# A change to a kernel

A Trainium2 kernel in raw Bass. Each change is traced through the code before it is run; then its result is given, and at the end why.

## The inputs

From the reference program:

~~~python
D_MODEL = 1024
BATCH = 1
SEQ = 1024
DEPTH = 1
D_MIX = D_MODEL
D_POOL = D_MIX // 2
POOL_WINDOWS = (2, 4, 8, 16)
N_POOL_GROUPS = len(POOL_WINDOWS)
POOL_GROUP = D_POOL // N_POOL_GROUPS
HEAD_DIM = 64
D_ATTN = D_MIX - D_POOL
N_HEADS = D_ATTN // HEAD_DIM
N_KV_HEADS = 2
GQA_GROUP = N_HEADS // N_KV_HEADS
D_KV = N_KV_HEADS * HEAD_DIM
WINDOW = 128
BLOCK = 128
IN_WIDTHS = (D_POOL, D_POOL, D_ATTN, D_KV, D_KV, D_ATTN)
D_IN = sum(IN_WIDTHS)
EPS = 1e-6
NEG_INF = -1e30
ROPE_THETA = 10000.0
RMS_EPS = 1e-6
NEG_INF_2 = -1e30
MLA_HEADS = 8
MLA_Q_RANK = 256
MLA_KV_RANK = 128
MLA_NOPE_DIM = 64
MLA_ROPE_DIM = 32
MLA_V_DIM = 64
MLA_QK_DIM = MLA_NOPE_DIM + MLA_ROPE_DIM
MLA_WIDTH = MLA_HEADS * MLA_V_DIM
Q_BLOCK = 128
DIL_CONFIGS = ((128, 1), (512, 4), (2048, 16))
DIL_GROUPS = len(DIL_CONFIGS)
DIL_HEADS_PER_GROUP = 8
DIL_HEAD_DIM = 64
DIL_HEADS = DIL_GROUPS * DIL_HEADS_PER_GROUP
DIL_QKV_WIDTH = DIL_HEADS * DIL_HEAD_DIM
IN_WIDTH = sum(IN_SPLITS)
def setup_inputs(seed=0):
    out = dict(first_inputs(seed))
    for name, value in second_inputs(seed + 1).items():
        if name != "x":
            out[name + "_2"] = value
    return out
def setup_inputs(seed=0):
    import zlib
    import numpy as np
    out = dict(_drawn_inputs(seed))
    spreads = {}
    factors = {'attn_sinks': 6.001,
     'attn_norm_g_2': 8.0,
     'b_gate_2': 8.0,
     'mla_q_norm_g_2': 8.0,
     'mla_kv_norm_g_2': 8.0,
     'w_uq_2': 2.814,
     'final_norm_g_2': 2.667}
    for name, (base, spread) in spreads.items():
        noise = np.random.default_rng([zlib.crc32(name.encode()), seed]).standard_normal(out[name].shape)
        drawn = base * np.exp(spread * noise) if base else spread * noise
        out[name] = __import__('jax').numpy.asarray(drawn.astype(out[name].dtype))
    for name, factor in factors.items():
        out[name] = (out[name] * factor).astype(out[name].dtype)
    return out
~~~

## The kernel

This version passes the check below. Parts that the changes do not touch are left out, as marked.

~~~python
from contextlib import ExitStack
import concourse.bass as bass
import numpy as np
from concourse import mybir
F32 = mybir.dt.float32
F32R = mybir.dt.float32r
I32 = mybir.dt.int32
ALU = mybir.AluOpType
ACT = mybir.ActivationFunctionType
AX_X = mybir.AxisListType.X
P = 128
S = 1024
D = 1024
KT = D // P
TT = S // P
COLS = 512
# ... lines 17 to 20 left out
HD = 64
POOL_W = (2, 4, 8, 16)
PAD = 16
G = 4
# ... lines 25 to 27 left out
MLA_R = 32
# ... lines 29 to 35 left out
Q_SCALE = float(MLA_QK) ** -0.5
# ... lines 37 to 64 left out
        "c_inv": np.ascontiguousarray(inv, np.float32),
        "c_freq": np.ascontiguousarray(np.concatenate([f32, f16])[None, :], np.float32),
        "c_ident": np.eye(P, dtype=np.float32),
    }
def hybrid_blocks_kernel(nc, x, w_in, pool_w, pool_scale, attn_sinks, w_out, norm_pre, norm_post,
                         positions, attn_norm_g, w_in_2, b_gate, q_norm_g, kv_norm_g, w_uq, w_ukv,
                         w_o_mla, w_o_dil, w_out_2, final_norm_g,
                         c_swa, c_mask, c_inv, c_freq, c_ident, out):
    ctx = ExitStack()
# ... lines 74 to 87 stand in the diff
        "masked": (("swa_masked", 16), ("d_masked", 48)),
        "row_max": (("swa_max", 16), ("d_max", 48)),
        "exponentials": (("swa_exp", 64), ("d_exp", 192)),
        "probs_transposed": (("swa_T", 16), ("d_T", 48)),
# ... lines 92 to 98 stand in the diff
    for b in range(2):
        shared[f"x_tile_in{b}"] = ((f"x_back{b}", 64), (f"x1_back{b}", 64))
        shared[f"tile_out{b}"] = ((f"x1_out{b}", 64), (f"d_store{b}", 192))
    alias = {}
    for own, users in shared.items():
        base = 0
        for name, count in users:
            alias[name] = own, base
            base += count
    def sem(name):
        name = alias.get(name, (name, 0))[0]
        if name not in sems:
            sems[name] = ctx.enter_context(nc.semaphore(name))
        return sems[name]
    def after(name, count):
        return sem(name), alias.get(name, (name, 0))[1] + count
# ... lines 115 to 118 left out
    def panel(w, c0, n=COLS):
        return [(k, n, w[:, k:k + CHUNK_K, c0:c0 + n]) for k in range(0, KT, CHUNK_K)]
    off2 = np.cumsum([0, C_Q, C_KV, MLA_R, 512, DIL_QKV, DIL_QKV, DIL_QKV, 512, D, D]).tolist()
    o_c, _, _, o_zm, o_q, o_k, o_v, o_zd, o_gm, o_gd, _ = off2
    panels = []
    index = {}
    def add(name, chunks):
        index[name] = len(panels)
# ... lines 127 to 155 left out
    x1_d = nc.dram_tensor("x1_scr", [S, D], F32, kind="Internal").ap()
# ... lines 157 to 159 left out
    g_d = nc.dram_tensor("gate_scr", [2 * D, S], F32, kind="Internal").ap()
# ... lines 161 to 171 left out
    ps = ctx.enter_context(nc.psum_tensor("ps", [P, 8, COLS], F32))
    ident = sb("ident", [P, P])
    stage = sb("w_stage", [P, STAGE, CHUNK_K, COLS])
    wh = sb("w_hi", [P, 2, KT, COLS], F32R)
    wl = sb("w_lo", [P, 2, KT, COLS], F32R)
    small = sb("small", [P, 88])
    EPS_C = small[:, 87:88]
    spare_c = small[:, 86:87]
    ssq, rstd = small[:, 0:8], small[:, 8:16]
# ... lines 181 to 186 left out
    ssq2 = small[:, 72:80]
# ... lines 188 to 201 left out
    junk = sb("x_sq", [P, D], F32, s0)
# ... lines 203 to 228 left out
    ysq = sb("y_sq", [P, D], F32, s3)
# ... lines 230 to 316 left out
    Mh, Ml = (sb(f"mergedT_{x}", [P, KT, S], F32R, b3) for x in ("hi", "lo"))
# ... lines 318 to 325 left out
    xo = sb("block_out", [P, TT, D], F32, s12)
    osq = sb("block_out_sq", [P, COLS], F32, s12)
    fin = sb("final", [P, 2, D], F32, s12)
    gfin = sb("gain_final", [P, D], F32, s12)
# ... lines 330 to 407 left out
    for u_, (g_, kind, _) in enumerate(D_UNITS):
        last_use[index[f"{kind}{g_}"]] = "d_done", u_ + 1
# ... lines 410 to 429 left out
    first_chunk = {name: chunk_end[i] - len(panels[i]) for name, i in index.items()}
    x_tok = x[0].rearrange("(t p) d -> t p d", p=P)
    @block.sync
    def _(sp):
        def head_load(h):
            Q, K = (x_[:].bitcast(F32) for x_ in (heads_q[h % 2], heads_k[h % 2]))
            nope, rope = slice(HD * h, HD * h + HD), slice(16 * h, 16 * h + 16)
# ... lines 437 to 442 left out
            if h >= 2:
                sp.wait_ge(*after("m_scored", TT * (h - 1)))
            for dst, src in moves:
                sp.dma_start(dst, src).then_inc(sem(f"head_in{h % 2}"), 16)
        def values_load():
            rows = v_d.rearrange("(t p) c -> p t c", p=P)
            for half in range(2):
                ts = slice(4 * half, 4 * half + 4)
                sp.dma_start(V2[:, ts].rearrange("p t h a c -> p t (h a c)").bitcast(F32), rows[:, ts, :]).then_inc(sem("v_in"), 16)
        for t in (1, 3):
            sp.dma_start(xt[:, t, :], x_tok[t]).then_inc(sem(f"x_in{t}"), 16)
        sp.dma_start(ident[:], c_ident).then_inc(sem("ident_in"), 16)
        for r, m, vec in vectors:
            sp.dma_start(vec_rows[r:r + m, :], vec[0].rearrange("(k p) -> k p", p=P)).then_inc(sem("vectors_in"), 16)
        n = 0
        for chunks in panels:
            for k, cols, src in chunks:
                if n == first_chunk["od"] + 2:
                    for r in range(SLOTS):
                        sp.wait_ge(*after(f"stage_out{r}", stage_total[r]))
                    sp.wait_ge(*after("dg_done", TT))
                    values_load()
                    sp.wait_ge(*after("dg_spill", 64))
                    head_load(0)
                if n == first_chunk["om"] + 2:
                    sp.wait_ge(*after("g_done", 48))
# ... lines 469 to 474 left out
                if n >= STAGE:
                    sp.wait_ge(*after("w_split", n - STAGE + 1))
                sp.dma_start(stage[:, n % STAGE, :, 0:cols], src).then_inc(sem(f"w_landed{n % STAGE}"), 16)
                n += 1
                if n == STAGE:
                    for t in range(4, TT):
                        sp.dma_start(xt[:, t, :], x_tok[t]).then_inc(sem(f"x_in{t}"), 16)
                if n == STAGE + 2:
                    with nc.allow_non_contiguous_dma(reason="vectors of one value a partition"):
                        for dst, vec in consts:
                            sp.dma_start(dst, vec).then_inc(sem("const"), 16)
                if n == STAGE + 8:
                    sp.wait_ge(*after("x_T", 16))
# ... lines 488 to 493 stand in the diff
            hi, lo = (x_[:, j, :] for x_ in dil_halves[half])
            if low:
                pool.wait_ge(*after("dil_hi", 4 * half + j + 1))
                nc.gpsimd.tensor_tensor(lo, lo.bitcast(F32), hi.bitcast(F32), ALU.subtract).then_inc(sem("dil_lo"), 1)
            else:
                pool.wait_ge(*after(f"dil_in{half}", 32))
                nc.gpsimd.tensor_scalar(hi, hi.bitcast(F32), 1.0, 0.0, ALU.mult, ALU.add).then_inc(sem("dil_hi"), 1)
        def split_high(n, parts):
            pool.wait_ge(*after(f"w_landed{n % STAGE}", 16 * (n // STAGE + 1)))
            for raw_, hi_, _ in parts:
                last = nc.gpsimd.tensor_scalar(hi_, raw_, 1.0, 0.0, ALU.mult, ALU.add)
            last.then_inc(sem("w_high"), 1)
        def split_low(n, parts, end=True):
            pool.wait_ge(*after("w_high", n + 1))
            for raw_, hi_, lo_ in parts:
                last = nc.gpsimd.tensor_tensor(lo_, raw_, hi_.bitcast(F32), ALU.subtract)
            if end:
                last.then_inc(sem("w_split"), 1)
        def m_gate(b):
# ... lines 513 to 515 left out
            nc.gpsimd.tensor_tensor(dst, dst, zm[0:HD, b % 4, :], ALU.mult).then_inc(sem("m_out"), 1)
        def zero_rows(h):
            for i, (x_, r0) in enumerate(((heads_q[h], HD + MLA_R), (heads_k[h], HD))):
# ... lines 519 to 521 left out
        def mla_loop(n, parts):
            pool.wait_ge(*after("g_done", 48))
            zero_rows(1)
            pool.wait_ge(*after("heads_zeroed", 4))
            for k in range(n_t):
                pool.wait_ge(*after("m_recip", k + 1))
                nc.gpsimd.tensor_scalar(pm[k % 2][:], pm[k % 2][:], m_sum[:, k % 8:k % 8 + 1], 0.0,
                                        ALU.mult, ALU.add).then_inc(sem("m_normed"), 1)
# ... lines 530 to 544 left out
        for p, chunks in enumerate(panels):
            if p == index["om"]:
# ... lines 547 to 553 left out
            for ci, (k, cols, src) in enumerate(chunks):
                raw = stage[:, (n + ci) % STAGE, :, 0:cols]
                hi = wh[:, p % 2, k:k + CHUNK_K, 0:cols]
                lo = wl[:, p % 2, k:k + CHUNK_K, 0:cols]
                parts = [(raw, hi, lo)]
                if p == index["q"]:
# ... lines 560 to 562 left out
                if p == index["mla"] and ci < 2:
                    parts = []
                    for i in range(CHUNK_K):
                        heads = raw[:, i].rearrange("p (h c) -> p h c", c=MLA_QK)
                        parts.append((heads[:, :, 0:HD], *(w[:, p % 2, i, 256 * ci:256 * ci + 256].rearrange("p (h c) -> p h c", c=HD)
                                                           for w in (wh, wl))))
                        for a in range(2):
                            f0, c0 = HD + 16 * a, P * a + 64 * ci
                            parts.append((heads[:, :, f0:f0 + 16], *(w[:, p % 2, 2 + i, c0:c0 + 64].rearrange("p (h f) -> p h f", f=16)
                                                                     for w in (wh, wl))))
# ... lines 573 to 587 left out
    def _(pe):
        def panel_ready(name):
            pe.wait_ge(*after("w_split", chunk_end[index[name]]))
# ... lines 591 to 594 left out
        def three_passes(acc, pairs):
            m = None
            for i, (ah, al, bh, bl) in enumerate(pairs):
                for j, (a, b) in enumerate(((ah, bh), (ah, bl), (al, bh))):
                    m = pe.matmul(acc, a, b, start=(i == 0 and j == 0),
                                  stop=(i == len(pairs) - 1 and j == 2))
            return m
# ... lines 602 to 606 left out
        def tok_unit(name, acc, hh, hl, toks, cols=COLS):
            s = index[name] % 2
            return three_passes(acc, [(toks(hh, k), toks(hl, k), wh[:, s, k, 0:cols], wl[:, s, k, 0:cols])
                                      for k in range(KT)])
        def plain_cols(m):
            return lambda w, s, k: w[:, s, k, P * m:P * m + P]
        def plain_toks(t):
            return lambda h, k: h[:, k, P * t:P * t + P]
# ... lines 615 to 849 left out
                m.then_inc(sem("g_done"), 1)
# ... lines 851 to 900 left out
        def d_proj(slot):
# ... lines 902 to 904 left out
            toks = value_tiles(g)[t][1] if kind == "v" else group_toks(g, t)
# ... lines 906 to 949 left out
        def d_values(g, i):
# ... lines 951 to 953 left out
            if i == 0:
                pe.wait_ge(*after("d_read", D_UNITS.index((g, "q", 0))))
# ... lines 956 to 998 left out
        def m_scores(i):
# ... lines 1000 to 1009 left out
            for j, (a, b) in enumerate(passes):
# ... lines 1011 to 1025 left out
        def m_values(b, part):
# ... lines 1027 to 1036 left out
            for i, (a, p) in enumerate(ops):
# ... lines 1038 to 1040 left out
        def y2_unit(u):
# ... lines 1042 to 1052 left out
            elif u >= 8:
                pe.wait_ge(*after("y2_read", u - 7))
            s = index[name] % 2
            c = P * (m_ % 4)
            for k in range(4):
# ... lines 1058 to 1063 left out
                w_hi, w_lo = (w[:, s, 4 * (m_ // 4) + k, c:c + P] for w in (wh, wl))
                for j, (a, b) in enumerate(((w_hi, h_), (w_hi, l_), (w_lo, h_))):
                    m = pe.matmul(ps[:, u % 8, :], a, b, start=(k == 0 and j == 0), stop=(k == 3 and j == 2))
            m.then_inc(sem("y2_done"), 1)
# ... lines 1068 to 1076 left out
            if 5 <= j:
                m_values((j - 5) // 2, (j - 5) % 2)
            if 2 <= j < n_t + 2:
                m_transposes(j - 2)
        for u in range(5, 4 * KT):
            y2_unit(u)
        for half, name in enumerate(("p0", "p1")):
            panel_ready(name)
            for t in range(TT):
                u = TT * half + t
# ... lines 1087 to 1093 stand in the diff
            act.dma_start(xt[:, t, :], x_tok[t]).then_inc(sem(f"x_in{t}"), 16)
        act.wait_ge(*after("zeroed", 1))
        act.activation(spare_c, EPS_C, ACT.Sqrt, scale=1.0 / D, bias=EPS_C)
        def x_root(t):
            act.wait_ge(*after(f"x_in{t}", 16))
            act.activation(junk[:], xt[:, t, :], ACT.Square, accum_out=ssq[:, t:t + 1]).then_inc(sem("x_sq"), 1)
            act.wait_ge(*after("x_sq", t + 1))
            act.activation(rstd[:, t:t + 1], ssq[:, t:t + 1], ACT.Sqrt, scale=1.0 / D, bias=EPS_C).then_inc(sem("x_root"), 1)
        def x_hi(n, k):
            act.wait_ge(*after("x_T", n * KT + k + 1))
            act.activation(hTh[:, k, COLS * n:COLS * n + COLS], ps[:, 4 + k % 4, :], ACT.Copy,
                           scale=gain_pre[:, k:k + 1]).then_inc(sem("x_hi"), 1)
        def u_evac(u):
            n, g = divmod(u, 4)
            act.wait_ge(*after("u_done", u + 1))
            act.activation(uT[:, g, PAD + COLS * n:PAD + COLS * n + COLS], ps[:, u % 4, :],
                           ACT.Copy).then_inc(sem("u_evac"), 1)
# ... lines 1111 to 1113 left out
        for k in range(KT):
            x_hi(0, k)
        for t in range(4, TT):
            x_root(t)
        for k in range(4):
            x_hi(1, k)
        for g in range(4):
            u_evac(g)
            if g % 2:
                for k in (g + 3, g + 4):
                    x_hi(1, k)
        for u in range(4, 8):
            u_evac(u)
        for u in range(8):
            act.wait_ge(*after("pg_done", u + 1))
            if u >= 2:
                act.wait_ge(*after("pg_mul", u - 1))
            act.activation(sg1[:, u % 2, :], ps[:, u % 2, :], ACT.Silu).then_inc(sem("pg_evac"), 1)
        for g in range(4):
            act.wait_ge(*after("pg_mul", 2 * g + 2))
            act.dma_start(pool_d[P * g:P * g + P, :], pmT[:, g, :]).then_inc(sem("pool_spill"), 16)
        act.wait_ge(*after("pool_spill", 64))
# ... lines 1136 to 1138 left out
        for u in range(8):
            act.wait_ge(*after("qkv_done", u + 1))
            m, n = divmod(u, HALF)
            sl = slice(COLS * n, COLS * n + COLS)
            dst = (kT[:, sl], vT[:, sl])[m] if u < 4 else qT[:, u - 4, 0:COLS]
            act.activation(dst, ps[:, u % 4, :], ACT.Copy, scale=HD ** -0.5 if u >= 4 else 1.0).then_inc(sem("qkv_evac"), 1)
            if u == 4:
                act.wait_ge(*after("v1_T", 2))
                for half in range(2):
                    act.activation(v1[:, 4 * half:4 * half + 4, :], ps[:, 4 + half, :], ACT.Copy).then_inc(sem("v1_evac"), 1)
        def fill_evac(f):
            name, n = FILL[f // 4]
            sl = slice(COLS * n, COLS * n + COLS)
            act.wait_ge(*after("fill_done", f + 1))
            if name == "q":
                act.activation(qT[:, f % 4, sl], ps[:, 6 + f % 2, :], ACT.Copy, scale=HD ** -0.5).then_inc(sem("fill_evac"), 1)
# ... lines 1155 to 1159 left out
        def swa_pT(i):
# ... lines 1161 to 1165 left out
            if nb == 1:
                act.activation(pT[:, 0:8:2, :], src[:, 0:8:2, :], ACT.Copy).then_inc(sem("swa_pT"), 1)
            else:
                act.activation(pT[:], src, ACT.Copy).then_inc(sem("swa_pT"), 1)
# ... lines 1170 to 1174 left out
        def pool_hi(u):
            n, k = divmod(u, 4)
            act.wait_ge(*after(f"pool_back{u % 2}", 16 * (u // 2 + 1)))
            act.activation(mTh[:, k, COLS * n:COLS * n + COLS], pmR[:, u % 2, :], ACT.Copy).then_inc(sem("pool_hi"), 1)
        def attn_hi(t):
            act.wait_ge(*after("swa_aT", t + 1))
            tk = slice(P * t, P * t + P)
            act.activation(mTh[:, 4:, tk], aT[:, :, tk], ACT.Copy).then_inc(sem("attn_hi"), 1)
        for i in range(steps + 4):
            if i < steps:
# ... lines 1185 to 1187 left out
                for j in range(G):
                    h = G * hh + j
                    act.activation(pr[:, i % 2, j, 0:nk], pr[:, i % 2, j, 0:nk], ACT.Exp,
                                   bias=st[:, t % 2, 0, h:h + 1], accum_out=st[:, t % 2, 1, h:h + 1]).then_inc(sem("swa_exp"), 1)
# ... lines 1192 to 1204 left out
        act.dma_start(gpost[:], norm_post[0:1, :].to_broadcast([P, D])).then_inc(sem("gpost"), 16)
# ... lines 1206 to 1213 left out
        def x1_root(t):
            if t >= 1:
                act.wait_ge(*after("x1_sq", t))
            act.wait_ge(*after("y_sq", t + 1))
            act.activation(ysq[:], x1[:, t % 2, :], ACT.Square, accum_out=ssq2[:, t:t + 1]).then_inc(sem("x1_sq"), 1)
            act.wait_ge(*after("x1_sq", t + 1))
            act.activation(ssq2[:, t:t + 1], ssq2[:, t:t + 1], ACT.Sqrt, scale=1.0 / D, bias=EPS_C).then_inc(sem("x1_root"), 1)
        def x1_hi(n):
            for k in range(KT):
                u = n * KT + k
                act.wait_ge(*after("x1_T", u + 1))
                act.activation(h2h[:, k, COLS * n:COLS * n + COLS], ps[:, Y_BANKS[u % 4] + 1, :], ACT.Copy,
                               scale=gain_2[:, k:k + 1]).then_inc(sem("x1_hi"), 1)
        x_back(0)
        x_back(1)
        for t in range(TT):
            act.wait_ge(*after("y_done", t + 1))
            if t >= 1:
                act.wait_ge(*after("y_sq", t))
            if t >= 2:
                act.wait_ge(*after("x1_sq", t - 1))
            act.activation(ysq[:].rearrange("p (b c) -> p b c", b=2), ps[:, Y_BANKS[t % 4]:Y_BANKS[t % 4] + 2, :], ACT.Square,
                           accum_out=ssq[:, t:t + 1]).then_inc(sem("y_sq"), 1)
            act.wait_ge(*after("y_sq", t + 1))
            act.activation(rstd[:, t:t + 1], ssq[:, t:t + 1], ACT.Sqrt, scale=1.0 / D, bias=EPS_C).then_inc(sem("y_root"), 1)
# ... lines 1239 to 1266 left out
                act.activation(c_sq[:, 0:w], c_sb[:, t, c0:c0 + w], ACT.Square, accum_out=c_ss[:, i, t:t + 1]).then_inc(sem("c_sqd"), 1)
# ... lines 1268 to 1322 left out
        def prep_high(x):
# ... lines 1324 to 1329 left out
            scale = 1.0
# ... lines 1331 to 1335 left out
            if kind == "c" and n < 2:
                dst, src, scale = cqh[:, n, sl], bank, gain_q[:, n:n + 1]
            elif kind == "c" and n == 2:
                dst, src, scale = ckh[:, sl], bank, gain_kv
# ... lines 1340 to 1346 left out
            else:
                dst, src = stage_half(x, 0), bank
                if kind == "n":
                    scale = Q_SCALE
# ... lines 1351 to 1380 left out
        def d_exp(g, i):
# ... lines 1382 to 1385 left out
            for j in range(G):
                h = G * hh + j
                o = osb[:, t % 2, :]
                act.activation(prd[:, i % 2, j, 0:nk], prd[:, i % 2, j, 0:nk], ACT.Exp, bias=o[:, COLS + h:COLS + h + 1],
                               accum_out=o[:, COLS + H1 + h:COLS + H1 + h + 1]).then_inc(sem("d_exp"), 1)
        def d_pT(g, i):
# ... lines 1392 to 1399 left out
            elif blocks[0][1] < P:
                w = blocks[0][1]
                act.activation(pTd[0:w, 0:8:2, :], src[0:w, 0:8:2, :], ACT.Copy)
                act.activation(pTd[:, 1:8:2, :], src[:, 1:8:2, :], ACT.Copy).then_inc(sem("d_pT"), 1)
            else:
                act.activation(pTd[:], src, ACT.Copy).then_inc(sem("d_pT"), 1)
# ... lines 1406 to 1409 left out
        for slot in range(D_SLOTS):
            done = unit_before(slot)
            if done and done[3] == "v":
# ... lines 1413 to 1418 left out
                act.activation(vd[:, t, :], ps[:, u % 2, :], ACT.Copy).then_inc(sem("d_read"), 1)
# ... lines 1420 to 1459 left out
        def zm_load(b):
# ... lines 1461 to 1463 left out
            else:
                act.wait_ge(*after("g_done", 48))
# ... lines 1466 to 1477 left out
        def m_half(b):
# ... lines 1479 to 1481 left out
            act.activation(am[0:HD, b % 4, :], ps[HD:P, 6 + b % 2, 0:256], ACT.Copy).then_inc(sem("m_half"), 1)
        for j in range(n_t + 5):
            if j >= 7 and j % 2:
                m_half((j - 7) // 2)
            if 2 <= j < n_t + 2:
# ... lines 1487 to 1489 left out
                for half in range(2):
                    act.wait_ge(*after("m_T", 2 * k + half + 1))
                    act.activation(PTh[:, (k // 2) % 2, 4 * half:4 * half + 4, P * (k % 2):P * (k % 2) + P],
                                   ps[:, 4 + half, :].rearrange("p (j c) -> p j c", c=P), ACT.Copy).then_inc(sem("m_hi"), 1)
# ... lines 1494 to 1497 left out
            if j < n_t:
                act.wait_ge(*after("m_max", j + 1))
                act.activation(pm[j % 2][:].rearrange("p (b c) -> p b c", b=2), ps[:, 2 * (j % 2):2 * (j % 2) + 2, :], ACT.Exp,
                               bias=rstd[:, j % 8:j % 8 + 1], accum_out=m_sum[:, j % 8:j % 8 + 1]).then_inc(sem("m_exp"), 1)
# ... lines 1502 to 1520 left out
        def mixer_hi(x_):
            act.wait_ge(*after(f"mixer_in{x_ % 2}", 16 * (x_ // 2 + 1)))
            act.activation(ah[:, x_, :], raw[:, x_ % 2, :], ACT.Copy).then_inc(sem("mixers_hi"), 1)
        def gates_in(u):
            o, r = divmod(u, 2 * KT)
            n, m_ = divmod(r, KT)
            if u >= 4:
                act.wait_ge(*after("y2_read", u - 3))
            r0 = D * (1 - o) + P * m_
# ... lines 1530 to 1548 left out
        for u in range(2 * KT):
            n, m_ = divmod(u, KT)
            act.wait_ge(*after("merged", u + 1))
            act.activation(Mh[:, m_, COLS * n:COLS * n + COLS], yg[:], ACT.Copy).then_inc(sem("merged_hi"), 1)
            if u + 4 < 2 * KT:
                gates_in(2 * KT + u + 4)
        out_tok = out[0].rearrange("(t p) d -> t p d", p=P)
        act.wait_ge(*after("y2_done", 4 * KT))
        act.wait_ge(*after("merged_lo", 2 * KT))
        for t in range(TT):
            act.dma_start(xo[:, t, :], x1_tok[t]).then_inc(sem(f"x1_back{t}"), 16)
        act.dma_start(gfin[:], final_norm_g.rearrange("(a d) -> a d", a=1).to_broadcast([P, D])).then_inc(sem("gfin"), 16)
# ... lines 1561 to 1567 stand in the diff
                act.wait_ge(*after("o_sq", u))
            act.activation(osq[:], xo[:, t, COLS * half:COLS * half + COLS], ACT.Square,
                           accum_out=(ssq, ssq2)[half][:, t:t + 1]).then_inc(sem("o_sq"), 1)
            if half:
                act.wait_ge(*after("o_total", t + 1))
# ... lines 1573 to 1581 stand in the diff
        def in_turn(ins):
            ins.then_inc(sem("vector_step"), 1)
            turns_taken[0] += 1
            dve.wait_ge(sem("vector_step"), turns_taken[0])
        nc.vector.memset(EPS_C, EPS).then_inc(sem("zeroed"), 1)
        for g in range(4):
            nc.vector.memset(uT[:, g, 0:PAD], 0.0)
        for t in range(TT):
            dve.wait_ge(*after("x_root", t + 1))
            nc.vector.reciprocal(rstd[:, t:t + 1], rstd[:, t:t + 1]).then_inc(sem("x_rstd"), 1)
            dve.wait_ge(*after("x_rstd", t + 1))
            nc.vector.tensor_scalar(xt[:, t, :], xt[:, t, :], rstd[:, t:t + 1], None, ALU.mult).then_inc(sem("x_scaled"), 1)
# ... lines 1594 to 1597 left out
            if t in (3, TT - 1):
                for u in range(2 * (t - 3), 2 * (t - 3) + KT):
                    k, n = u % KT, u // KT
                    sl = slice(COLS * n, COLS * n + COLS)
                    dve.wait_ge(*after("x_hi", u + 1))
                    nc.vector.scalar_tensor_tensor(hTl[:, k, sl], ps[:, 4 + u % 4, :], gain_pre[:, k:k + 1],
                                                   hTh[:, k, sl].bitcast(F32), ALU.mult, ALU.subtract).then_inc(sem("x_evac"), 1)
# ... lines 1605 to 1608 left out
        in_turn(nc.vector.tensor_scalar(sinks_n, sinks_p, -1.0, None, ALU.mult))
        dve.wait_ge(*after("pool_c", 80))
        def pool_mul(u):
            g, n = divmod(u, 2)
            sl = slice(COLS * n, COLS * n + COLS)
            dve.wait_ge(*after("mix_done", u + 1))
            nc.vector.tensor_scalar(pmT[:, g, sl], ps[:, 4 + u % 2, :], pscale[:, g:g + 1], None,
                                    ALU.mult).then_inc(sem("mix_evac"), 1)
        def pool_finish(g):
            pool_mul(2 * g)
            pool_mul(2 * g + 1)
            for n in range(HALF):
                u = 2 * g + n
                sl = slice(COLS * n, COLS * n + COLS)
                dve.wait_ge(*after("pg_evac", u + 1))
                dve.wait_ge(*after("mix_evac", u + 1))
                nc.vector.tensor_tensor(pmT[:, g, sl], pmT[:, g, sl], sg1[:, u % 2, :], ALU.mult).then_inc(sem("pg_mul"), 1)
        for g, w in enumerate(POOL_W):
            dve.wait_ge(*after("u_evac", 5 + g))
            src, d, bufs = uT[:, g, :], 1, [sA, sB]
            while d < w:
                dst = bufs[0][:]
                in_turn(nc.vector.tensor_tensor(dst[:, PAD:], src[:, PAD:], src[:, PAD - d:PAD + S - d], ALU.add))
# ... lines 1632 to 1635 left out
            in_turn(nc.vector.scalar_tensor_tensor(pooled[:, g % 2, :], src[:, PAD:], 1.0 / w, uT[:, g, PAD:],
                                                ALU.mult, ALU.subtract))
            in_turn(nc.vector.tensor_tensor(edge_t[:], src[:, PAD:2 * PAD], edge[:, g, :], ALU.mult))
            in_turn(nc.vector.tensor_tensor(pooled[:, g % 2, 0:PAD], edge_t[:], uT[:, g, PAD:2 * PAD], ALU.subtract))
# ... lines 1640 to 1647 left out
        def softmax_in(i):
            t, hh = divmod(i, HH)
            hs = slice(G * hh, G * hh + G)
# ... lines 1651 to 1663 left out
        def normalise(i):
# ... lines 1665 to 1673 left out
            nc.vector.tensor_tensor(dst, ps[:, 4, 0:256].rearrange("p (a j d) -> p a j d", a=2, d=HD),
                                    st[:, t % 2, 1, hs].rearrange("p (a j) -> p a j", a=2).unsqueeze(3).to_broadcast([P, 2, 2, HD]),
                                    ALU.mult).then_inc(sem("swa_out"), 1)
        def back(t):
# ... lines 1678 to 1680 left out
            nc.vector.tensor_tensor(dst, ps[:, 5, :].rearrange("p (j c) -> p j c", c=P), dst, ALU.mult).then_inc(sem("swa_aT"), 1)
# ... lines 1682 to 1703 left out
        def x1_scale(t):
            dve.wait_ge(*after("x1_root", t + 1))
            nc.vector.reciprocal(ssq2[:, t:t + 1], ssq2[:, t:t + 1]).then_inc(sem("x1_rstd"), 1)
            dve.wait_ge(*after("x1_rstd", t + 1))
            nc.vector.tensor_scalar(xt2[:, t, :], x1[:, t % 2, :], ssq2[:, t:t + 1], None, ALU.mult).then_inc(sem("x1_scaled"), 1)
        def x1_lo(n):
            for k in range(KT):
                u = n * KT + k
                sl = slice(COLS * n, COLS * n + COLS)
                dve.wait_ge(*after("x1_hi", u + 1))
                nc.vector.scalar_tensor_tensor(h2l[:, k, sl], ps[:, Y_BANKS[u % 4] + 1, :], gain_2[:, k:k + 1],
                                               h2h[:, k, sl].bitcast(F32), ALU.mult, ALU.subtract).then_inc(sem("x1_evac"), 1)
        for t in range(TT):
            dve.wait_ge(*after("y_root", t + 1))
            nc.vector.reciprocal(rstd[:, t:t + 1], rstd[:, t:t + 1]).then_inc(sem("y_rstd"), 1)
            dve.wait_ge(*after("y_rstd", t + 1))
            nc.vector.scalar_tensor_tensor(yn[:].rearrange("p (b c) -> p b c", b=2), ps[:, Y_BANKS[t % 4]:Y_BANKS[t % 4] + 2, :], rstd[:, t:t + 1],
                                           gpost[:].rearrange("p (b c) -> p b c", b=2), ALU.mult, ALU.mult).then_inc(sem("y_read"), 1)
            dve.wait_ge(*after("y_read", t + 1))
            dve.wait_ge(*after(f"x_back{t % 2}", 16 * (t // 2 + 1)))
            if t >= 2:
                dve.wait_ge(*after(f"x1_out{t % 2}", 16 * (t // 2)))
                dve.wait_ge(*after("x1_scaled", t - 1))
# ... lines 1727 to 1768 left out
                                        ALU.mult).then_inc(sem("c_scaled"), 1)
# ... lines 1770 to 1799 left out
        def prep_low(x):
            kind, i, n = PREP[x]
            bank = ps[:, 4 + x % 4, :]
            if kind == "t":
                dve.wait_ge(*after("prepared", x + 1))
                nc.vector.tensor_scalar((cosT, sinT)[i][:, COLS * n:COLS * n + COLS], bank, Q_SCALE, None,
                                        ALU.mult).then_inc(sem("prep_read"), 1)
# ... lines 1807 to 1809 left out
            if kind == "c" and n < 2:
                last = nc.vector.scalar_tensor_tensor(cql[:, n, sl], bank, gain_q[:, n:n + 1], cqh[:, n, sl].bitcast(F32),
                                                      ALU.mult, ALU.subtract)
            elif kind == "c" and n == 2:
                last = nc.vector.scalar_tensor_tensor(ckl[:, sl], bank, gain_kv, ckh[:, sl].bitcast(F32), ALU.mult, ALU.subtract)
            else:
                lo, hi = stage_low(x)
                if kind == "n":
                    last = nc.vector.scalar_tensor_tensor(lo, bank, Q_SCALE, hi, ALU.mult, ALU.subtract)
                elif kind == "v":
                    last = nc.vector.tensor_tensor(lo, bank.rearrange("p (h c) -> p h c", c=HD), hi, ALU.subtract)
                else:
                    last = nc.vector.tensor_tensor(lo, bank[0:MLA_R] if kind == "c" else bank, hi, ALU.subtract)
            last.then_inc(sem("prep_read"), 1)
# ... lines 1824 to 1831 left out
        def rotate(u, r, g, t):
# ... lines 1833 to 1835 left out
            nc.vector.tensor_tensor(rc[:].rearrange("p (h f) -> p h f", f=FREQS), src, cos, ALU.mult).then_inc(sem("rope_cos"), 1)
            nc.vector.tensor_tensor(rs[:].rearrange("p (h f) -> p h f", f=FREQS), src, sin, ALU.mult).then_inc(sem("d_read"), 1)
# ... lines 1838 to 1845 left out
        def d_soft(g, i):
# ... lines 1847 to 1853 left out
            for b in range(2):
                sc = ps[:, 3 + b, :].rearrange("p (j k) -> p j k", j=2)[:, :, 0:nk]
                mask = masks[:, mc:mc + nk].unsqueeze(1).to_broadcast([P, 2, nk])
                last = nc.vector.tensor_tensor(dst[:, b::2, :], sc, mask, ALU.add)
            last.then_inc(sem("d_masked"), 1)
# ... lines 1859 to 1861 left out
            c0 = COLS + G * hh
            nc.vector.tensor_reduce(osb[:, t % 2, c0:c0 + G], dst, AX_X, ALU.max, negate=True).then_inc(sem("d_max"), 1)
# ... lines 1864 to 1884 left out
        in_turn(nc.vector.tensor_tensor(joint[:], nm[0], nm[1], ALU.min))
        in_turn(nc.vector.tensor_tensor(joint[:], joint[:], nm[2], ALU.min))
# ... lines 1887 to 1889 left out
        for g in range(3):
            in_turn(nc.vector.tensor_tensor(den[g], den[g], coef[:, g], ALU.mult))
        in_turn(nc.vector.tensor_tensor(dsum[:], den[0], den[1], ALU.add))
        in_turn(nc.vector.tensor_tensor(dsum[:], dsum[:], den[2], ALU.add))
        in_turn(nc.vector.reciprocal(dsum[:], dsum[:]))
        for g in range(3):
            in_turn(nc.vector.tensor_tensor(coef[:, g], coef[:, g], dsum[:], ALU.mult))
        dve.wait_ge(*after("zd_in", 64))
        def gate(t):
            dve.wait_ge(*after("jointT", t + 1))
            nc.vector.tensor_tensor(dgT[:, :, P * t:P * t + P], ps[:, 4 + t % 2, :].rearrange("p (j c) -> p j c", c=P),
                                    zdT[:, :, P * t:P * t + P], ALU.mult).then_inc(sem("dg_done"), 1)
        for t in range(TT):
# ... lines 1903 to 1905 left out
            for g in range(3):
                nc.vector.tensor_tensor(wsum[:, g, :].rearrange("p (h d) -> p h d", d=HD),
                                        nums[:, t % 2, g, :].rearrange("p (h d) -> p h d", d=HD),
                                        coef[:, g, t, :].unsqueeze(2).to_broadcast([P, H1, HD]), ALU.mult).then_inc(sem("weighted"), 1)
            dve.wait_ge(*after("weighted", 3 * t + 3))
            in_turn(nc.vector.tensor_tensor(wsum[:, 0, :], wsum[:, 0, :], wsum[:, 1, :], ALU.add))
# ... lines 1912 to 1918 left out
        for j in range(n_t + 5):
            if 3 <= j < n_t + 3:
                k = j - 3
                for half in range(2):
                    dve.wait_ge(*after("m_hi", 2 * k + half + 1))
                    dst = (slice(None), (k // 2) % 2, slice(4 * half, 4 * half + 4), slice(P * (k % 2), P * (k % 2) + P))
                    nc.vector.tensor_tensor(PTl[dst], ps[:, 4 + half, :].rearrange("p (j c) -> p j c", c=P),
                                            PTh[dst].bitcast(F32), ALU.subtract).then_inc(sem("m_lo"), 1)
            if 1 <= j <= n_t:
                k = j - 1
                dve.wait_ge(*after("m_exp", k + 1))
                total = m_sum[:, k % 8:k % 8 + 1]
                nc.vector.reciprocal(total, total).then_inc(sem("m_recip"), 1)
            if j >= 7 and j % 2:
                m_add((j - 7) // 2)
            if j < n_t:
# ... lines 1935 to 1937 left out
                nc.vector.tensor_reduce(rstd[:, j % 8:j % 8 + 1], ps[:, 2 * (j % 2):2 * (j % 2) + 2, :].rearrange("p b c -> p (b c)"),
# ... lines 1939 to 1943 left out
        for u in range(4 * KT):
            o, r = divmod(u, 2 * KT)
            n, m_ = divmod(r, KT)
            sl = slice(COLS * n, COLS * n + COLS)
            dve.wait_ge(*after("y2_done", u + 1))
            dve.wait_ge(*after(f"gates_in{u % 4}", 16 * (u // 4 + 1)))
            if o == 0:
                nc.vector.tensor_tensor(yd[:, m_, sl], ps[:, u % 8, :], gg[:, u % 4, :], ALU.mult).then_inc(sem("y2_read"), 1)
                if u in (1, 3, 5, 7):
                    mixer_lo(u // 2)
                continue
            if r == 0:
                dve.wait_ge(*after("y2_read", 2 * KT))
            if r >= 1:
                dve.wait_ge(*after("merged_lo", r))
            nc.vector.tensor_tensor(yg[:], ps[:, u % 8, :], gg[:, u % 4, :], ALU.mult).then_inc(sem("y2_read"), 1)
            dve.wait_ge(*after("y2_read", u + 1))
# ... lines 1961 to 1967 stand in the diff
            dve.wait_ge(*after(f"x1_back{t}", 16))
            nc.vector.tensor_tensor(xo[:, t, sl], ps[:, u % 8, :], xo[:, t, sl], ALU.add).then_inc(sem("o_read"), 1)
            if half:
                dve.wait_ge(*after("o_sq", u + 1))
                nc.vector.tensor_tensor(rstd[:, t:t + 1], ssq[:, t:t + 1], ssq2[:, t:t + 1], ALU.add).then_inc(sem("o_total"), 1)
                dve.wait_ge(*after("o_root", t + 1))
                nc.vector.reciprocal(rstd[:, t:t + 1], rstd[:, t:t + 1]).then_inc(sem("o_rstd"), 1)
                dve.wait_ge(*after("o_rstd", t + 1))
                if t == 0:
                    dve.wait_ge(*after("gfin", 16))
# ... lines 1978 to 1983 stand in the diff
        "w_o_mla_2", "w_o_dil_2", "w_out_2", "final_norm_g_2"]
def kernel(**inputs):
    import concourse.bacc as bacc
    from concourse.bass_utils import run_bass_kernel_spmd
    nc = bacc.Bacc("TRN2", target_bir_lowering=False, num_devices=1)
    arrays, args = {}, []
    for name in _INS:
        arrays[f"in_{name}"] = np.ascontiguousarray(inputs[name])
    arrays.update(constants())
    for name, a in arrays.items():
        args.append(nc.dram_tensor(name, a.shape, mybir.dt.from_np(a.dtype), kind="ExternalInput").ap())
    out = nc.dram_tensor("out_0", (1, S, D), F32, kind="ExternalOutput").ap()
# ... lines 1996 to 1998 left out
~~~

## The check

Each version is built for the chip and then run in the instruction-level simulator with its race detector on. The run must end, and the outputs must be finite and agree with the reference within bounds. A version can fail by a data race, a semaphore race, a deadlock, NaN or inf, wrong values, a read of memory that it has not written, or a refusal by the build. The simulator fills memory that was never written with NaN and refuses most reads of bytes that still belong to an earlier tile.

## Change 1, to the kernel above

~~~diff
--- before.py
+++ after.py
@@ -74,14 +74,14 @@
     sems = {}
     shared = {
         "product_done": (("u_done", 8), ("pg_done", 8), ("qkv_done", 8), ("fill_done", 12), ("y_done", TT),
-                         ("c_done", TT), ("g_done", 48), ("y2_done", 4 * KT), ("o_done", 2 * TT)),
+                         ("c_done", TT), ("g_done", 48), ("y2_done", 4 * KT), ("o_done", 2 * TT + 1)),
         "product_copied": (("u_evac", 8), ("pg_evac", 8), ("qkv_evac", 8), ("fill_evac", 12), ("c_evac", TT), ("g_evac", 48)),
-        "product_used": (("pg_mul", 8), ("y_read", TT), ("y2_read", 4 * KT), ("o_read", 2 * TT)),
+        "product_used": (("pg_mul", 8), ("y_read", TT), ("y2_read", 4 * KT), ("o_read", 2 * TT + 1)),
         "input_transposed": (("x_T", 16), ("x1_T", 16)),
-        "input_high": (("x_hi", 16), ("x1_hi", 16)),
+        "input_high": (("x_hi", 16), ("x1_hi", 16), ("last_scaled", 1)),
         "input_split": (("x_evac", 16), ("x1_evac", 16)),
-        "rows_scaled": (("x_scaled", TT), ("x1_scaled", TT), ("c_scaled", 2 * TT)),
-        "squared": (("x_sq", TT), ("y_sq", TT), ("c_sqd", 2 * TT), ("o_sq", 2 * TT)),
+        "rows_scaled": (("x_scaled", TT), ("x1_scaled", TT), ("c_scaled", 2 * TT), ("last_gained", 3)),
+        "squared": (("x_sq", TT), ("y_sq", TT), ("c_sqd", 2 * TT), ("o_sq", 2 * TT + 1)),
         "rooted": (("x_root", TT), ("y_root", TT), ("c_root", 2), ("o_root", TT)),
         "inverted": (("x_rstd", TT), ("y_rstd", TT), ("o_rstd", TT)),
         "scored": (("swa_scored", 16), ("d_scored", 48)),
@@ -92,7 +92,7 @@
         "probs_copied": (("swa_pT", 16), ("d_pT", 48)),
         "values_summed": (("swa_valued", 16), ("d_valued", 48)),
         "values_copied": (("swa_out", 16), ("d_out", 48)),
-        "pool_in_out": (("pool_c", 80), ("pool_spill", 64)),
+        "pool_in_out": (("pool_c", 80), ("pool_spill", 64), ("last_out", 32)),
     }
     for t in range(TT):
         shared[f"rows_in{t}"] = ((f"x_in{t}", 16),)
@@ -488,6 +488,8 @@
                     sp.dma_start(pool_wt[:], pool_w[0].rearrange("g c d -> c g d")).then_inc(sem("pool_c"), 16)
                     for g in range(4):
                         sp.dma_start(edge[:, g, :], c_inv[g:g + 1, :].to_broadcast([P, PAD])).then_inc(sem("pool_c"), 16)
+        sp.wait_ge(*after("final", TT))
+        sp.dma_start(out[0, P * (TT - 1):, COLS:], fin[:, 1, COLS:]).then_inc(sem("last_out"), 16)
     @block.gpsimd
     def _(pool):
         def dil_split(half, j, low):
@@ -1087,7 +1089,14 @@
                 if t in (0, 4) and half == 0:
                     pe.wait_ge(*after("merged_lo", 2 * t + 8))
                 pe.wait_ge(*(after("o_read", u - 7) if u >= 8 else after("y2_read", 4 * KT - 7 + u)))
-                tok_unit(name, ps[:, u % 8, :], Mh, Ml, plain_toks(t)).then_inc(sem("o_done"), 1)
+                if u < 2 * TT - 1:
+                    tok_unit(name, ps[:, u % 8, :], Mh, Ml, plain_toks(t)).then_inc(sem("o_done"), 1)
+                    continue
+                s, toks = index[name] % 2, plain_toks(t)
+                for i, c in enumerate((slice(0, COLS // 2), slice(COLS // 2, COLS))):
+                    pe.wait_ge(*after("o_read", u + i - 7))
+                    three_passes(ps[:, (u + i) % 8, c], [(toks(Mh, k), toks(Ml, k), wh[:, s, k, c], wl[:, s, k, c])
+                                                   for k in range(KT)]).then_inc(sem("o_done"), 1)
     @block.scalar
     def _(act):
         for t in (0, 2):
@@ -1561,7 +1570,7 @@
         def out_store(t):
             act.wait_ge(*after("final", t + 1))
             act.dma_start(out_tok[t], fin[:, t % 2, :]).then_inc(sem(f"out_stored{t % 2}"), 16)
-        for u in range(2 * TT):
+        for u in range(2 * TT - 1):
             half, t = divmod(u, TT)
             act.wait_ge(*after("o_read", u + 1))
             if u >= 1:
@@ -1573,9 +1582,24 @@
                 act.activation(rstd[:, t:t + 1], rstd[:, t:t + 1], ACT.Sqrt, scale=1.0 / D, bias=EPS_C).then_inc(sem("o_root"), 1)
                 if t >= 1:
                     out_store(t - 1)
-        out_store(TT - 1)
-        for b in range(2):
-            act.wait_ge(*after(f"out_stored{b}", 16 * TT // 2))
+        last, total = TT - 1, rstd[:, TT - 1:]
+        for i, acc in enumerate((ssq2[:, last:], spare_c)):
+            act.wait_ge(*after("o_read", 2 * TT + i))
+            act.wait_ge(*after("o_sq", 2 * TT - 1 + i))
+            act.activation(osq[:, 0:COLS // 2], xo[:, last, COLS + COLS // 2 * i:COLS + COLS // 2 * (i + 1)], ACT.Square,
+                           accum_out=acc).then_inc(sem("o_sq"), 1)
+            if i == 0:
+                out_store(last - 1)
+        act.wait_ge(*after("o_total", TT))
+        act.activation(total, total, ACT.Sqrt, scale=1.0 / D, bias=EPS_C).then_inc(sem("o_root"), 1)
+        act.wait_ge(*after("o_rstd", TT))
+        act.wait_ge(*after("last_gained", 3))
+        act.activation(fin[:, 1, 0:COLS], fin[:, 1, 0:COLS], ACT.Copy, scale=total).then_inc(sem("last_scaled"), 1)
+        act.wait_ge(*after("last_scaled", 1))
+        act.dma_start(out_tok[last][:, 0:COLS], fin[:, 1, 0:COLS]).then_inc(sem("last_out"), 16)
+        act.wait_ge(*after("out_stored0", 16 * TT // 2))
+        act.wait_ge(*after("out_stored1", 16 * (TT // 2 - 1)))
+        act.wait_ge(*after("last_out", 32))
     @block.vector
     def _(dve):
         turns_taken = [0]
@@ -1961,7 +1985,7 @@
             nc.vector.tensor_tensor(yg[:], yg[:], yd[:, m_, sl], ALU.add).then_inc(sem("merged"), 1)
             dve.wait_ge(*after("merged_hi", r + 1))
             nc.vector.tensor_tensor(Ml[:, m_, sl], yg[:], Mh[:, m_, sl].bitcast(F32), ALU.subtract).then_inc(sem("merged_lo"), 1)
-        for u in range(2 * TT):
+        for u in range(2 * TT - 1):
             half, t = divmod(u, TT)
             sl = slice(COLS * half, COLS * half + COLS)
             dve.wait_ge(*after("o_done", u + 1))
@@ -1978,6 +2002,29 @@
                 if t >= 2:
                     dve.wait_ge(*after(f"out_stored{t % 2}", 16 * (t // 2)))
                 nc.vector.scalar_tensor_tensor(fin[:, t % 2, :], xo[:, t, :], rstd[:, t:t + 1], gfin[:], ALU.mult, ALU.mult).then_inc(sem("final"), 1)
+        last, total = TT - 1, rstd[:, TT - 1:]
+        def last_gain(c0, c1):
+            nc.vector.tensor_tensor(fin[:, 1, c0:c1], xo[:, last, c0:c1], gfin[:, c0:c1], ALU.mult).then_inc(sem("last_gained"), 1)
+        dve.wait_ge(*after("out_stored1", 16 * (TT // 2 - 1)))
+        last_gain(0, COLS)
+        for i in range(2):
+            c0 = COLS // 2 * i
+            c1 = c0 + COLS // 2
+            dve.wait_ge(*after("o_done", 2 * TT + i))
+            nc.vector.tensor_tensor(xo[:, last, COLS + c0:COLS + c1], ps[:, (2 * TT - 1 + i) % 8, c0:c1], xo[:, last, COLS + c0:COLS + c1],
+                                    ALU.add).then_inc(sem("o_read"), 1)
+            dve.wait_ge(*after("o_read", 2 * TT + i))
+            last_gain(COLS + c0, COLS + c1)
+            dve.wait_ge(*after("o_sq", 2 * TT + i))
+            if i == 0:
+                in_turn(nc.vector.tensor_tensor(total, ssq[:, last:], ssq2[:, last:], ALU.add))
+            else:
+                nc.vector.tensor_tensor(total, total, spare_c, ALU.add).then_inc(sem("o_total"), 1)
+        dve.wait_ge(*after("o_root", TT))
+        nc.vector.reciprocal(total, total).then_inc(sem("o_rstd"), 1)
+        dve.wait_ge(*after("o_rstd", TT))
+        dve.wait_ge(*after("last_gained", 3))
+        nc.vector.tensor_scalar(fin[:, 1, COLS:], fin[:, 1, COLS:], total, None, ALU.mult).then_inc(sem("final"), 1)
     ctx.close()
 _INS = ["x", "w_in", "pool_w", "pool_scale", "attn_sinks", "w_out", "norm_pre", "norm_post", "positions_2",
         "attn_norm_g_2", "w_in_2", "b_gate_2", "mla_q_norm_g_2", "mla_kv_norm_g_2", "w_uq_2", "w_ukv_2",
~~~

### Trace

1. The diff, hunk by hunk.
- Hunk 1: counts `o_done`, `o_read`, `o_sq` go from 16 to 17; new aliases `last_scaled` (on `input_high`) and `last_gained` (on `rows_scaled`).
- Hunk 2: new alias `last_out` (32) on the DMA semaphore `pool_in_out`.
- Hunk 3: SP waits `final` 8 and stores `fin[:, 1, COLS:]` to rows 896.., columns 512.. of `out`.
- Hunk 4: PE splits unit u=15 into two 256-column groups, `ps[:, 7, 0:256]` and `ps[:, 0, 256:512]`.
- Hunks 5 and 6: the ACT loop stops at u=14; a tail handles tile 7 with `osq`, `ssq2[:, 7:]`, `spare_c`, `rstd[:, 7:]`, `fin[:, 1, 0:COLS]`.
- Hunks 7 and 8: the DVE loop stops at u=14; a tail writes `fin[:, 1]`, `xo[:, 7, 512:]`, `rstd[:, 7:]`.

2. Alias bases. Each changed or new name is last in its tuple, so no other base moves. `last_scaled` base 32, `last_gained` base 8+8+16=32, `last_out` base 80+64=144, awaited at 176. Can earlier increments meet the new waits? ACT produces all of `x_hi`, `x1_hi` and `last_scaled`; 33 is reached only by the new Copy. `last_gained` 3 is value 35, three DVE increments after 32. `pool_spill` was fully awaited by ACT (`act.wait_ge(*after("pool_spill", 64))`) long before. The two `last_out` DMAs are awaited only at their full sum. SP's increment follows `final` 8, which follows ACT's `o_root` 8, so it is ordered behind that old wait. No ambiguous wait appears.

3. PE banks. At u=15 the line above the new code waits `o_read` 8; then i=0 waits `o_read` 15+0-7=8 and writes bank 7. The previous user of bank 7 is u=7, whose DVE read is increment 8. Closed. For i=1: waits `o_read` 9, bank (16)%8=0. The previous user of bank 0 is u=8, read by increment 9. That matches too. DVE reads bank 7 after `o_done` 16 while PE writes bank 0: different banks, which is what the Trainium skill's page "PSUM — Partial Sum Buffer" requires for two engines at once. Each group begins with `start=(i == 0 and j == 0)` in its own bank. `o_done` ends at 15+2=17. Weight columns `c` equal the PSUM columns, and DVE reads `ps[:, 7, 0:256]` and `ps[:, 0, 256:512]`, adding to `xo[:, 7, 512:768]` and `[768:1024]`. Indices agree.

4. DVE read of `xo[:, 7, 0:512]` in `last_gain(0, COLS)`. The writer is the DVE add at u=7 (`o_read` 8). No DVE wait on `o_read` is printed before the tail. But at u=8 DVE waits `o_sq` 9; ACT issues that square after `act.wait_ge(*after("o_read", 9))`. So the write is complete through ACT. `xo[:, 7]` from DRAM was awaited at u=7 by `x1_back7` 16, covering the whole row. `gfin` was awaited at t==0 of half 1 (u=8). All three inputs are ordered.

5. Reuse of `fin[:, 1]`. Earlier writers are t=1, 3, 5; stores increment `out_stored1` to 16, 32, 48. The tail waits `16 * (TT // 2 - 1)` = 48, the store of tile 5. ACT issues `out_store(5)` at u=14 (t=6, `out_store(t - 1)`), needing `final` 6 from DVE at u=13. It is issued before DVE needs it, and since that store waited for `final` 6, the DVE write of t=5 is also complete. Slot 1 is free.

6. Handshake in the tail, by values. After the loops: `o_read` 15, `o_sq` 15, `o_total`, `o_root`, `o_rstd`, `final` 7 each.
- DVE i=0: waits `o_done` 16, add gives `o_read` 16, waits 16, `last_gain(512, 768)`, waits `o_sq` 16.
- ACT i=0: waits `o_read` 16 and `o_sq` 15, squares into `ssq2[:, 7:]`, `o_sq` 16; `out_store(6)` waits `final` 7, given at u=14.
- DVE: `total = ssq[:, 7] + ssq2[:, 7]` in turn. i=1: `o_done` 17, `o_read` 17, third gain, waits `o_sq` 17.
- ACT i=1: waits `o_read` 17, `o_sq` 16, squares into `spare_c`, `o_sq` 17.
- DVE adds, `o_total` 8; ACT root, `o_root` 8; DVE reciprocal, `o_rstd` 8; DVE scale, `final` 8; SP stores.
Every wait has its increment ahead of it; no cycle forms.

7. Statistics. `ssq = small[:, 0:8]`, `rstd = small[:, 8:16]`, `ssq2 = small[:, 72:80]`, so the slices `[:, 7:]` are one column each. `ssq[:, 7]` was written at u=7 (`o_sq` 8), covered by the wait on 16. Does `spare_c` hold a stale value that the accumulator adds onto? It was written at the start by `act.activation(spare_c, EPS_C, ACT.Sqrt, ...)`. The printed code shows `accum_out` replacing its column: `ssq[:, t]` is used by `x_root`, again by `y_sq`, again here, with no clearing printed between, and each use needs a fresh sum. Were it added, the value is about 1e-3 against a sum over 1024 squares. That first write carries no increment of its own, but the next ACT instructions increment `x_sq`, which ACT awaits, and ACT's queue is strict FIFO per the same skill page. Other uses of column 86 would lie in lines left out; none is printed.

8. Writes to `total`. The last earlier users of `rstd[:, 7]` are the `m_exp` bias reads, finished before `y2_done`/`merged`. The first add is fenced by `in_turn` before the second add reads it. ACT's root waits `o_total` 8; the reciprocal waits `o_root` 8; both final readers wait `o_rstd` 8. Two readers at once, no writer. `in_turn` keeps its own counter, one more turn.

9. `osq`. The i=0 square waits `o_sq` 15, the u=14 write; i=1 waits 16. Shapes are [128, 256] on both sides. ACT reads `xo[:, 7, 512:768]` while DVE's gain reads it too, in SBUF: harmless. DVE's i=1 write goes to 768:1024, disjoint from ACT's i=0 read.

10. Final scaling and stores. ACT rewrites `fin[:, 1, 0:512]` after `last_gained` 3; DVE rewrites `fin[:, 1, 512:]` after the same wait. The halves are disjoint. ACT's DMA waits `last_scaled` 1, SP's waits `final` 8. Destinations: `out_tok[7][:, 0:512]` and `out[0, 896:, 512:]`, both [128, 512], together the whole tile. `ACT.Copy` with a pointer scale already appears as `scale=gain_pre[:, k:k + 1]`, an fp32 [128,1] SBUF column like `total`. The value is (x·g)·rstd instead of (x·rstd)·g, a rounding difference.

11. Removed block and end waits. `out_store(7)` is gone, so `out_stored1` ends at 48, awaited at 48. `out_stored0`: t=0, 2, 4, 6 give 64; `16 * TT // 2` = 128//2 = 64. `last_out` 32 covers both new DMAs. SP's new wait sits after its last panel load, so no weight chunk is held behind it.

12. Weighing. No unordered access, ambiguous wait, cycle or illegal operand was found, and no memory was added. The riskiest new access is the PE write into bank 0 for i=1, closed by `pe.wait_ge(*after("o_read", u + i - 7))` at value 9; next is the reuse of `fin[:, 1]`, closed by `out_stored1` 48. The version is expected to pass.

Verdict before the run: it passes the check (chance of passing: 85 in 100).

### Result

The version passed the check. It also gave the right result on a Trainium2 chip.

## Why change 1 passed

A near version failed with a data race:

~~~text
PsumBankConflict: PSUM bank conflict (core 0): DVE READ(ps) and the earlier PE WRITE(ps) both use PSUM bank 7, partitions 0-31, and nothing orders them: the earlier instruction is PE instruction #8249 and engine DVE is only synchronized with PE instructions through #8225.
Prior Instruction I-10802 :  PE Matmult out=[dt.float32@ps_set+3840:[[4096, 128], [1, 256]]] in=[dt.float32r@w_hi_set+7936:[[8192, 128], [1, 256]], dt.float32r@mergedT_lo_set+8064:[[8192, 128], [1, 128]]] start_tensor_calc=False stop_tensor_calc=True tile_size=(128, 128) tile_position=(0, 0)  update:S[product_done]++1
[cut]
~~~

From that version to this one:

~~~diff
--- before.py
+++ after.py
@@ -1094,6 +1094,7 @@
                     continue
                 s, toks = index[name] % 2, plain_toks(t)
-                for c in (slice(0, COLS // 2), slice(COLS // 2, COLS)):
-                    three_passes(ps[:, u % 8, c], [(toks(Mh, k), toks(Ml, k), wh[:, s, k, c], wl[:, s, k, c])
+                for i, c in enumerate((slice(0, COLS // 2), slice(COLS // 2, COLS))):
+                    pe.wait_ge(*after("o_read", u + i - 7))
+                    three_passes(ps[:, (u + i) % 8, c], [(toks(Mh, k), toks(Ml, k), wh[:, s, k, c], wl[:, s, k, c])
                                                    for k in range(KT)]).then_inc(sem("o_done"), 1)
     @block.scalar
@@ -2011,5 +2012,5 @@
             c1 = c0 + COLS // 2
             dve.wait_ge(*after("o_done", 2 * TT + i))
-            nc.vector.tensor_tensor(xo[:, last, COLS + c0:COLS + c1], ps[:, (2 * TT - 1) % 8, c0:c1], xo[:, last, COLS + c0:COLS + c1],
+            nc.vector.tensor_tensor(xo[:, last, COLS + c0:COLS + c1], ps[:, (2 * TT - 1 + i) % 8, c0:c1], xo[:, last, COLS + c0:COLS + c1],
                                     ALU.add).then_inc(sem("o_read"), 1)
             dve.wait_ge(*after("o_read", 2 * TT + i))
~~~

The easiest place to break is the split last unit, u=15: DVE reads the first 256-column piece after `o_done` 16 while PE is still writing the second. The deciding rule is in the Trainium skill's page "PSUM — Partial Sum Buffer": two engines on one bank and quadrant collide even at disjoint columns, so the guard goes by bank.

This version keeps the pieces apart: PE writes `ps[:, (u + i) % 8, c]`, bank 7 then bank 0, and DVE reads `ps[:, (2 * TT - 1 + i) % 8, c0:c1]`. Bank 0 was last used by u=8; `pe.wait_ge(*after("o_read", u + i - 7))` waits for 9, the DVE read of that unit.

The near version wrote both pieces to `ps[:, u % 8, c]`. The message names bank 7 and a 256-wide PE write at offset 3840 = 7·512 + 256, the second piece, with `stop_tensor_calc=True`. DVE is synchronized through #8225; #8249 is 24 later, and one piece is 8·3 = 24 matmuls. The DVE line is cut, but the only printed DVE read of `ps` between the waits on `o_done` 16 and 17 is the i=0 add. In the original kernel `o_done` came only after the bank's whole group, so no read overlapped a write. No chip run of the near version is shown; the skill page gives a collision error for such an overlap.

The trace in hindsight. Step 3 decided it: banks 7 and 0 for the two pieces, with `o_read` 9 freeing bank 0. The counts hold: bases 32, 32, 144; `last_out` at 176; `out_stored0` 64, `out_stored1` 48. Step 7 inferred that `accum_out` replaces its column and could not see other uses of `spare_c`; the correct values, on the chip too, show the sum came out right, but not whether the earlier value of about 1e-3 was replaced or added. Step 8's ordering of the `m_exp` reads of `rstd[:, 7]` rested partly on left-out lines; the clean run raised no race or hang there.

To carry over. When one matmul unit is split into column pieces so that another engine can read the first piece early, check that each piece has its own PSUM bank, since disjoint columns of one bank still collide. Check also that PE waits for the last read of the newly borrowed bank.
